# Product-key routing: decoding the picked ranks to key indices by an integer xor and a minimum, and an earlier hand-over of the low-part work to the vector engine

A Trainium2 kernel in raw Bass, reviewed for correctness before it was run.

## The reference

~~~python
import math
import jax, jax.numpy as jnp
from jax import lax
import numpy as np
D_MODEL = 2048
BATCH = 1
SEQ = 512
DEPTH = 1
P_DIM = 256
CONV_CH = 1024
CONV_WIDTH = 31
ATTN_HEADS = 8
ATTN_HEAD_DIM = 64
ATTN_V_DIM = 2 * ATTN_HEAD_DIM
Q_BLOCK = 128
N_BRANCHES = 2
PEER_HEADS = 8
PEER_N_KEYS = 128
PEER_N_EXPERTS = PEER_N_KEYS * PEER_N_KEYS
PEER_KEY_DIM = 256
PEER_HALF = PEER_KEY_DIM // 2
PEER_TOPK = 16
TOKEN_BLOCK = 128
LN_EPS = 1e-5
ALPHA = (2.0 * DEPTH) ** 0.25
BETA = (8.0 * DEPTH) ** -0.25
COL_CONV = 2 * CONV_CH
COL_Q = ATTN_HEADS * 2 * ATTN_HEAD_DIM
COL_K = ATTN_HEADS * 2 * ATTN_HEAD_DIM
COL_V = ATTN_HEADS * ATTN_V_DIM
COL_GATE = N_BRANCHES * D_MODEL
IN_COLS = COL_CONV + COL_Q + COL_K + COL_V + COL_GATE
SPLITS = (COL_CONV, COL_CONV + COL_Q, COL_CONV + COL_Q + COL_K, COL_CONV + COL_Q + COL_K + COL_V)
kernel_name = "hybrid_conv_diffattn_peer_deepnorm"
def lambda_init(layer_idx):
    return 0.8 - 0.6 * math.exp(-0.3 * layer_idx)
def layer_norm(x, g, b):
    xf = x.astype(jnp.float32)
    mu = jnp.mean(xf, axis=-1, keepdims=True)
    var = jnp.mean(jnp.square(xf - mu), axis=-1, keepdims=True)
    return ((xf - mu) * lax.rsqrt(var + LN_EPS)).astype(x.dtype) * g + b
def rms_norm(x, g):
    xf = x.astype(jnp.float32)
    ms = jnp.mean(jnp.square(xf), axis=-1, keepdims=True)
    return (xf * lax.rsqrt(ms + LN_EPS)).astype(x.dtype) * g
def alibi_slopes():
    return jnp.asarray(2.0 ** (-8.0 * np.arange(1, ATTN_HEADS + 1) / ATTN_HEADS), dtype=jnp.float32)
def conformer_conv(a, dw_w, dw_b, ln_g, ln_b, w_pw):
    h = a[..., :CONV_CH] * jax.nn.sigmoid(a[..., CONV_CH:])
    h = lax.conv_general_dilated(
        h, dw_w.astype(h.dtype), window_strides=(1,), padding=[(CONV_WIDTH - 1, 0)],
        dimension_numbers=('NWC', 'WIO', 'NWC'), feature_group_count=CONV_CH) + dw_b
    h = layer_norm(h, ln_g, ln_b)
    h = jax.nn.silu(h)
    return h @ w_pw
def diff_attention(q, k, v, lam, lam_init, subln_g, w_o, slopes):
    B, S, _ = q.shape
    nb = S // Q_BLOCK
    scale = ATTN_HEAD_DIM ** -0.5
    qb = q.reshape(B, nb, Q_BLOCK, ATTN_HEADS, 2, ATTN_HEAD_DIM).transpose(1, 0, 3, 4, 2, 5)
    kh = k.reshape(B, S, ATTN_HEADS, 2, ATTN_HEAD_DIM).transpose(0, 2, 3, 1, 4)
    vh = v.reshape(B, S, ATTN_HEADS, ATTN_V_DIM).transpose(0, 2, 1, 3)
    kpos = jnp.arange(S)
    def block(args):
        qblk, bi = args
        s = jnp.einsum('bhmqd,bhmkd->bhmqk', qblk, kh).astype(jnp.float32) * scale
        qpos = bi * Q_BLOCK + jnp.arange(Q_BLOCK)
        dist = qpos[:, None] - kpos[None, :]
        bias = -slopes[:, None, None] * dist.astype(jnp.float32)[None]
        s = jnp.where((dist >= 0)[None, None, None], s + bias[None, :, None], -jnp.inf)
        pr = jax.nn.softmax(s, axis=-1)
        a = pr[:, :, 0] - lam * pr[:, :, 1]
        return jnp.einsum('bhqk,bhkv->bhqv', a.astype(vh.dtype), vh)
    o = lax.map(block, (qb, jnp.arange(nb)))
    o = o.transpose(1, 0, 3, 2, 4).reshape(B, S, ATTN_HEADS, ATTN_V_DIM)
    o = rms_norm(o, subln_g) * (1.0 - lam_init)
    return o.reshape(B, S, ATTN_HEADS * ATTN_V_DIM) @ w_o
def peer(x, w_q, sub_keys, u_tab, v_tab):
    B, S, D = x.shape
    xt = x.reshape((B * S) // TOKEN_BLOCK, TOKEN_BLOCK, D)
    def block(xb):
        q = (xb @ w_q).reshape(TOKEN_BLOCK, PEER_HEADS, 2, PEER_HALF)
        s = jnp.einsum('thcd,hcnd->thcn', q, sub_keys).astype(jnp.float32)
        vals, idx = lax.top_k(s, PEER_TOPK)
        cand = vals[:, :, 0, :, None] + vals[:, :, 1, None, :]
        cand_ids = idx[:, :, 0, :, None] * PEER_N_KEYS + idx[:, :, 1, None, :]
        best, pos = lax.top_k(cand.reshape(TOKEN_BLOCK, PEER_HEADS, PEER_TOPK * PEER_TOPK), PEER_TOPK)
        ids = jnp.take_along_axis(cand_ids.reshape(TOKEN_BLOCK, PEER_HEADS, PEER_TOPK * PEER_TOPK), pos, axis=-1)
        g = jax.nn.softmax(best, axis=-1)
        u = u_tab[ids]
        v = v_tab[ids]
        h = jax.nn.gelu(jnp.einsum('td,thkd->thk', xb, u))
        w = (g * h.astype(jnp.float32)).astype(xb.dtype)
        return jnp.einsum('thk,thkd->td', w, v)
    return lax.map(block, xt).reshape(B, S, D)
def setup_inputs(seed: int = 0) -> dict:
    key = jax.random.key(seed)
    ks = jax.random.split(key, 32)
    f32 = jnp.float32
    L, D = DEPTH, D_MODEL
    def nrm(k, shape, scale):
        return jax.random.normal(k, shape, f32) * scale
    w_in = jnp.concatenate([
        nrm(ks[2], (L, D, COL_CONV), D ** -0.5),
        nrm(ks[3], (L, D, COL_Q + COL_K), D ** -0.5),
        nrm(ks[4], (L, D, COL_V), BETA * D ** -0.5),
        nrm(ks[5], (L, D, COL_GATE), D ** -0.5),
    ], axis=-1)
    return {
        "x": nrm(ks[0], (BATCH, SEQ, D), 1.0),
        "p": nrm(ks[1], (DEPTH, BATCH, SEQ, P_DIM), 1.0),
        "w_in": w_in,
        "b_gate": nrm(ks[6], (L, COL_GATE), 0.02),
        "conv_dw_w": nrm(ks[7], (L, CONV_WIDTH, 1, CONV_CH), CONV_WIDTH ** -0.5),
        "conv_dw_b": nrm(ks[8], (L, CONV_CH), 0.02),
        "conv_ln_g": 1.0 + nrm(ks[9], (L, CONV_CH), 0.02),
        "conv_ln_b": nrm(ks[10], (L, CONV_CH), 0.02),
        "conv_w_out": nrm(ks[11], (L, CONV_CH, D), BETA * CONV_CH ** -0.5),
        "attn_lambda_q1": nrm(ks[12], (L, ATTN_HEAD_DIM), 0.1),
        "attn_lambda_k1": nrm(ks[13], (L, ATTN_HEAD_DIM), 0.1),
        "attn_lambda_q2": nrm(ks[14], (L, ATTN_HEAD_DIM), 0.1),
        "attn_lambda_k2": nrm(ks[15], (L, ATTN_HEAD_DIM), 0.1),
        "attn_subln_g": 1.0 + nrm(ks[16], (L, ATTN_V_DIM), 0.02),
        "attn_w_o": nrm(ks[17], (L, COL_V, D), BETA * COL_V ** -0.5),
        "w_out": nrm(ks[18], (L, D, D), BETA * D ** -0.5),
        "ln1_g": 1.0 + nrm(ks[19], (L, D), 0.02),
        "ln1_b": nrm(ks[20], (L, D), 0.02),
        "peer_w_q": nrm(ks[21], (L, D, PEER_HEADS * PEER_KEY_DIM), D ** -0.5),
        "peer_sub_keys": nrm(ks[22], (L, PEER_HEADS, 2, PEER_N_KEYS, PEER_HALF), PEER_HALF ** -0.5),
        "peer_u": nrm(ks[23], (L, PEER_N_EXPERTS, D), D ** -0.5),
        "peer_v": nrm(ks[24], (L, PEER_N_EXPERTS, D), BETA),
        "ln2_g": 1.0 + nrm(ks[25], (L, D), 0.02),
        "ln2_b": nrm(ks[26], (L, D), 0.02),
        "ple_w_proj": nrm(ks[27], (L, P_DIM, D), BETA * P_DIM ** -0.5),
        "ple_w_gate": nrm(ks[28], (L, D, D), D ** -0.5),
        "ple_b_gate": nrm(ks[29], (L, D), 0.02),
    }
def reference(x, p, w_in, b_gate, conv_dw_w, conv_dw_b, conv_ln_g, conv_ln_b, conv_w_out,
              attn_lambda_q1, attn_lambda_k1, attn_lambda_q2, attn_lambda_k2, attn_subln_g, attn_w_o,
              w_out, ln1_g, ln1_b, peer_w_q, peer_sub_keys, peer_u, peer_v, ln2_g, ln2_b,
              ple_w_proj, ple_w_gate, ple_b_gate):
    B, S, D = x.shape
    slopes = alibi_slopes()
    for i in range(DEPTH):
        lam_init = lambda_init(i)
        proj = x @ w_in[i]
        a_conv, q, k, v, g_logits = jnp.split(proj, SPLITS, axis=-1)
        y_conv = conformer_conv(a_conv, conv_dw_w[i], conv_dw_b[i], conv_ln_g[i], conv_ln_b[i], conv_w_out[i])
        lam = (jnp.exp(jnp.sum(attn_lambda_q1[i] * attn_lambda_k1[i]).astype(jnp.float32))
               - jnp.exp(jnp.sum(attn_lambda_q2[i] * attn_lambda_k2[i]).astype(jnp.float32)) + lam_init)
        y_attn = diff_attention(q, k, v, lam, lam_init, attn_subln_g[i], attn_w_o[i], slopes)
        gates = jax.nn.sigmoid(g_logits + b_gate[i]).reshape(B, S, N_BRANCHES, D)
        mixed = gates[:, :, 0] * y_conv + gates[:, :, 1] * y_attn
        x = layer_norm(ALPHA * x + mixed @ w_out[i], ln1_g[i], ln1_b[i])
        x = layer_norm(ALPHA * x + peer(x, peer_w_q[i], peer_sub_keys[i], peer_u[i], peer_v[i]), ln2_g[i], ln2_b[i])
        e = p[i] @ ple_w_proj[i]
        x = x + jax.nn.sigmoid(x @ ple_w_gate[i] + ple_b_gate[i]) * e
    return x
_drawn_inputs = setup_inputs
def setup_inputs(seed=0):
    import zlib
    import numpy as np
    out = dict(_drawn_inputs(seed))
    spreads = {}
    factors = {'b_gate': 5.839,
     'conv_dw_b': 3.31,
     'conv_ln_g': 4.55,
     'conv_ln_b': 5.011,
     'attn_lambda_q2': 6.65,
     'attn_subln_g': 3.994,
     'ln2_g': 2.843,
     'ln2_b': 3.023,
     'ple_b_gate': 8.0}
    for name, (base, spread) in spreads.items():
        noise = np.random.default_rng([zlib.crc32(name.encode()), seed]).standard_normal(out[name].shape)
        drawn = base * np.exp(spread * noise) if base else spread * noise
        out[name] = __import__('jax').numpy.asarray(drawn.astype(out[name].dtype))
    for name, factor in factors.items():
        out[name] = (out[name] * factor).astype(out[name].dtype)
    return out
~~~

## The kernel before

This version passed the check below.

Parts that the change does not touch are left out, as marked.

~~~python
from contextlib import ExitStack
import concourse.bass as bass
from concourse import mybir
P = 128
F32 = mybir.dt.float32
F32R = mybir.dt.float32r
U32 = mybir.dt.uint32
ALU = mybir.AluOpType
ACT = mybir.ActivationFunctionType
AX = mybir.AxisListType
D = 2048
T = 512
TT = T // P
KD = D // P
CH = 1024
NH = 8
W = 31
NK = 128
TOPK = 16
PH = 8
ALPHA = 2.0 ** 0.25
LAM0 = 0.2
EPS = 1e-5
U1 = 8 * NH
U1T = 8
U2 = KD
U3 = KD
U4 = 2 * PH
U5 = 128
U6 = 128
U7 = 2
U8 = KD
B1 = 0
B1T = B1 + 2 * U1
B2 = B1T + 2 * U1T
B3 = B2 + 2 * U2
B4 = B3 + 2 * U3
B5 = B4 + 2 * U4
B6 = B5 + 2 * U5
B7 = B6 + 2 * U6
B8 = B7 + 2 * U7
NB = B8 + 2 * U8
NU = NB // 2
AHEAD = 4
FIRST_GATE_TAIL = 3 * NH
TD = T - P
NX = 32
TU = TD - NX
NJ = P // NX
NP = PH * TOPK
NRT = 6
PRE = 8
SOFT = 3
POST = PRE + 8 * NRT
RING = 4
NXP = NP // NJ
NUP = NXP + NP
N_TOP, N_REST = 4, 4
NCAND = N_TOP * TOPK + (TOPK - N_TOP) * N_REST
V_ROWS = [(0, 0, 0, 1, 2, 2, 2, 2), (1, 1, 1, 2, 1, 2, 1, 2), (1, 2, 1, 2, 1, 2, 1, 2), (1, 2, 1, 2, 1, 2, 1, 2),
          (1, 1, 1, 2, 1, 1, 1, 2), (1, 2, 1, 2, 1, 2, 1, 2), (1, 1, 1, 1, 0, 0, 0, 0)]
V_EARLY, V_LOOPED, V_EVE, V_LAST = 4, 4, 5, 6
V_PER = sum(V_ROWS[V_LOOPED])
V_START = [sum(sum(r) for r in V_ROWS[:n]) for n in range(V_EARLY + 1)]
V_START += [V_START[V_LOOPED] + 10 * V_PER]
V_START += [V_START[V_EVE] + sum(V_ROWS[V_EVE])]
assert V_START[V_LAST] + sum(V_ROWS[V_LAST]) == NUP
assert V_START[V_LOOPED] % 4 == 0 and 2 * V_PER % 4 == 0 and V_START[V_EARLY - 1] >= NXP
NTG = 24
TILE_DOTS = [j % 4 != 3 for j in range(32)]
POST_DOTS = [j % 5 != 4 and j < 20 for j in range(4 * (64 - POST))]
assert sum(TILE_DOTS) == NTG and NTG * NRT + sum(POST_DOTS) == NUP and NTG % RING == 0
assert NTG < NXP <= 2 * NTG
PUTS = 3 * NP
PUT_ROW = [6 + 150 * j // PUTS for j in range(PUTS)]
SUM_BLOCKS = 200
PUT_HEADS = [(a, h) for h in range(7) for a in (0, 1)]
PUT_HEADS += [(2, 0), (0, 7), (2, 1), (1, 7)] + [(2, h) for h in range(2, 8)]
PUT_ORDER = [(a, h * TOPK + k) for a, h in PUT_HEADS for k in range(TOPK)]
assert sorted(PUT_ORDER) == [(a, n) for a in range(TD // P) for n in range(NP)]
LEAD = 2
DVE_LO = B5 + 4 * PRE
C_BIAS, C_LNG, C_LNB, C_SLOPE, NCPAR = W, W + 1, W + 2, W + 3, W + 5
V_LN1G, V_LN1B, V_LN2G, V_LN2B, V_PLEB, V_BG, V_SUB = 0, 16, 32, 48, 64, 80, 112
NPV = 113
def build(nc, ws, xT, pT, cpar, pvec, lamT, keysT, u_tab, v_tab, out):
    out2 = out.rearrange("b t d -> (b t) d")
    gate_sp = nc.dram_tensor("gate_spill", (2 * KD, P, T), F32).ap()
    eg_sp = nc.dram_tensor("expert_spill", (NK, P, 2, TU), F32).ap()
    eg_flat = eg_sp.rearrange("k p c (t o) -> (k p c t) o", o=1)
    with ExitStack() as ctx:
        def sem(name):
            return ctx.enter_context(nc.semaphore(name))
        KB = 1024
        base = 16512
        size = 212832 - 64
        ctx.enter_context(nc.sbuf_tensor("arena", [P, size // 4], F32))
# ... lines 98 to 107 left out
        wlo = at("wlo", o_wlo, [P, 4, 1024], F32R)
        ahi = at("ahi", o_ahi, [P, KD, T], F32R)
        alo = at("alo", o_alo, [P, KD, T], F32R)
        xin = at("xin", o_r, [P, KD, T])
        oThi = at("oThi", o_r, [P, NH, T], F32R)
        oTlo = at("oTlo", o_r + 16 * KB, [P, NH, T], F32R)
        res = at("res", o_r, [P, KD, T])
        x1e = at("x1e", o_ahi, [P, KD, T])
        x1t = at("x1t", o_alo, [P, KD, T])
        urows = at("urows", o_s, [P, RING, D])
        vrows = at("vrows", o_alo, [P, RING, D])
        swhi = at("swhi", o_s, [P, NH, T], F32R)
        conv = at("conv", o_s + 16 * KB, [P, NH, T])
        swlo = at("swlo", o_s + 16 * KB, [P, NH, T], F32R)
        xwhi = [at(f"xwhi{i}", o, [P, 8, TU], F32R) for i, o in enumerate((o_s, o_ahi))]
        xwlo = [at(f"xwlo{i}", o + 12 * KB, [P, 8, TU], F32R) for i, o in enumerate((o_s, o_ahi))]
        yacc = at("yacc", o_s + 24 * KB, [P, D])
        yx = at("yx", o_ahi + 24 * KB, [P, D])
        eT = at("eT", o_s, [P, KD, T])
        c = [o_c]
        def small(name, shape, dt=F32):
            n = 4
            for s in shape[1:]:
                n *= s
            t = at(name, c[0], shape, dt)
            c[0] += (n + 31) // 32 * 32
            return t
        ident = small("ident", [P, P])
        ones = small("ones", [P, P])
        iota = small("iota", [P, NK])
        par = small("par", [P, NH, NCPAR])
        pv = small("pv", [P, NPV])
        lamv = small("lamv", [64, 4])
        lamp = small("lamp", [64, 2])
        lame = small("lame", [P, 2])
        nlam = small("nlam", [P, 1])
        sub8 = small("sub8", [P, 1])
        eps = small("eps", [P, 1])
        gcol = small("gcol", [P, TD // P])
        sel = small("sel", [P, NX])
        o_phase = c[0]
        glu = small("glu", [P, W - 1 + T])
        sg = small("sg", [P, T])
        sc = small("sc", [P, 2, T])
        aN = small("aN", [P, T])
        cur = small("cur", [P, NCPAR])
        nmx = small("nmx", [P, 2])
        sums = small("sums", [P, 2])
        rcp = small("rcp", [P, 2])
        rl = small("rl", [P, 1])
        ssq = small("ssq", [P, TT])
        rms = small("rms", [P, TT])
        rrms = small("rrms", [P, TT])
        assert c[0] <= o_phase + 12 * KB
        acc = sc[:, 0]
        o_after_ln = o_phase + 12 * KB
        c[0] = o_after_ln
        gout = small("gout", [P, 2, T])
        on = small("on", [P, T])
        oTf = small("oTf", [P, T])
        junk = small("junk", [P, P])
# ... lines 169 to 182 left out
        nrm = small("nrm", [P, 2, T])
        assert c[0] <= o_after_ln
        c[0] = o_after_ln
        gl = small("gl", [P, 2, 2, T])
        o_mt = c[0]
        mt = small("mt", [P, T])
        o_xr = c[0]
        xr = small("xr", [P, 2, T])
        msum = small("msum", [P, T])
        assert c[0] <= size
        keys = at("keys", o_after_ln, [P, 2 * PH, NK])
        c[0] = o_phase
        s4b = small("s4b", [P, TT, NK])
        cand = small("cand", [P, TT, NCAND])
        cand2 = small("cand2", [P, TT, NCAND])
        assert c[0] <= o_after_ln
        c[0] = o_after_ln + 8 * KB
        qs = small("qs", [P, 2, T])
        assert c[0] <= size
        c[0] = o_s
        top = small("top", [P, 2, TT, TOPK])
        topi = small("topi", [P, 2, TT, TOPK], U32)
        best = small("best", [P, TT, PH, TOPK])
        bnow = small("bnow", [P, TT, TOPK])
        pnow = small("pnow", [P, TT, TOPK], U32)
        gsum = small("gsum", [P, TT * PH])
        grcp = small("grcp", [P, TT * PH])
        assert c[0] <= o_s + 16 * KB
        c[0] = o_s + 16 * KB
        know = small("know", [P, 2, TT, PH, TOPK])
        bpos = small("bpos", [P, TT, PH, TOPK], U32)
        pick = small("pick", [P, 2, TT, PH, TOPK])
        gn = small("gn", [P, TT, PH, TOPK])
        pab = small("pab", [P, 4, 2 * NP], U32)
        assert c[0] <= o_c
        c[0] = o_after_ln
        pabf = small("pabf", [P, 4, 2 * NP])
        pij = small("pij", [P, 2, 2 * NP])
        term = small("term", [P, 2, 2 * NP])
        assert c[0] <= o_after_ln + 8 * KB
        c[0] = o_phase
        gd = small("gd", [P, NP])
        idf = small("idf", [P, NP])
        idx = small("idx", [P, NP], U32)
        hd = small("hd", [P, NP])
        xg = small("xg", [P, 2, NXP])
        hx = small("hx", [P, NXP])
        goff = small("goff", [P, TD // P, NP], U32)
        gval = small("gval", [P, TD // P, NP])
        o_route = c[0]
        gflat = small("gflat", [P, TD // P, NP])
        gone = small("gone", [P, TD // P, NP])
        same = small("same", [P, 3, NP])
        xsrc = small("xsrc", [P, 2, NP])
        c[0] = o_route
        hg = small("hg", [P, 2, 2, 2, TU])
        wt = small("wt", [P, 2, TU])
        o_route_end = c[0]
        c[0] = max(c[0], o_after_ln + 8 * KB)
        hst = small("hst", [P, 2, TU])
        msum2 = at("msum2", o_after_ln, [P, T])
        sqo = [sqe, at("sqo1", o_xr, [P, 2, T]), at("sqo2", o_after_ln + 4 * KB, [P, 2, T])]
        sqsum = [at("sqsum0", o_mt, [P, T]), at("sqsum1", o_mt, [P, T]), at("sqsum2", o_after_ln + 2 * KB, [P, T])]
        o_p = c[0]
        c[0] = o_p
        assert c[0] <= size
        c[0] = o_after_ln
        sig = small("sig", [P, 2, T])
        yT = small("yT", [P, 2, T])
# ... lines 252 to 257 left out
        ps = [ctx.enter_context(nc.psum_tensor(f"bank{i}", [P, T], F32)) for i in range(4)]
        quad = ctx.enter_context(nc.psum_tensor("quad", [P, D], F32))
# ... lines 260 to 345 left out
        def _(sp):
# ... lines 347 to 360 left out
            sp.wait_ge(const_ok, 1)
            with sp.Fori(0, NK // 4) as i:
                for s in range(2):
                    load_unit(2 * i + s, s)
                k4 = sp.snap(i * 4)
                sp.dma_start(eg_sp[bass.ds(k4, 4), :, 1].rearrange("k p t -> p k t"),
                             zero[:].unsqueeze(1).broadcast_to((P, 4, TU))).then_inc(zero_out, 16)
            with sp.Fori(NK // 4, (U1 + U1T) // 2) as i:
                for s in range(2):
                    load_unit(2 * i + s, s)
# ... lines 371 to 419 left out
                            sp.wait_ge(gelu_out[s], 16 * U5 // 2)
                    load_unit(g * 8 + (B6 // 2 + k), k % 2)
                    if k % 2 == 1 and k // 2 < hg_pairs:
                        sp.wait_ge(wt_ok, g * 8 + (8 + k + 1))
                        load_hg(sp.snap(g * 4 + (6 + k // 2)), k // 2 % 2)
            group_loads(0, first=True)
            with sp.Fori(1, 14) as g:
                group_loads(g)
            group_loads(14, hg_pairs=2)
            for k in range(8):
                load_unit(B6 // 2 + 15 * 8 + k, k % 2)
            with sp.Fori(0, (U7 + U8) // 2 - 1) as i:
                for s in range(2):
                    load_unit(2 * i + (B7 // 2 + s), s)
            for s in range(2):
                sp.wait_ge(out_done[s], 16 * KD // 2)
        @block.gpsimd
        def _(pool):
            nc.gpsimd.memset(ones[:], 1.0)
            nc.gpsimd.memset(eps[:], EPS)
            nc.gpsimd.memset(zero[:], 0.0)
            nc.gpsimd.iota(gcol[:], [[P, TD // P]], base=TU, channel_multiplier=1,
                           allow_small_or_imprecise_dtypes=True)
            nc.gpsimd.memset(ident[:], 0.0)
            nc.gpsimd.memset(glu[:, 0:W - 1], 0.0)
            nc.gpsimd.iota(iota[:], [[1, NK]], base=0, channel_multiplier=0,
                           allow_small_or_imprecise_dtypes=True)
            nc.gpsimd.iota(nd[:], [[1, T]], base=-(T - P), channel_multiplier=-1,
                           allow_small_or_imprecise_dtypes=True)
            pool.drain()
            nc.gpsimd.affine_select(out=ident[:], in_=ident[:], compare_op=ALU.not_equal, fill=1.0,
                                    base=0, pattern=[[-1, P]], channel_multiplier=1)
            nc.gpsimd.affine_select(out=nd[:], in_=nd[:], compare_op=ALU.is_ge, fill=-1e30,
                                    base=T - P, pattern=[[-1, T]], channel_multiplier=1)
            pool.drain().then_inc(const_ok, 1)
            def lo_part(b, s):
                pool.wait_ge(hi_done, b + 1)
                nc.gpsimd.tensor_tensor(wlo[:, s], raw[:, s // 2, s % 2], whi[:, s].bitcast(F32),
                                        ALU.subtract).then_inc(lo_done, 1)
            def lo_parts(first, n):
                with pool.Fori(0, n // 4) as i:
                    for s in range(4):
                        lo_part(4 * i + (first + s), s)
            def sum_squares(i, n):
                for k in range(1, n, 2):
                    pool.wait_ge(ln[i]["sqr"], k + 1)
                    this = sqo[i][:, k // 2 % 2]
                    if k == 1:
                        ad = nc.gpsimd.tensor_copy(sqsum[i][:], this)
                    else:
                        pool.drain()
                        ad = nc.gpsimd.tensor_tensor(sqsum[i][:], sqsum[i][:], this, ALU.add)
                    ad.then_inc(ln[i]["sqr_sum"], 1)
            def spread_picks():
                pool.wait_ge(xsrc_ok, 1)
                for j in range(NJ):
                    pool.dma_start(xg[j * NX:(j + 1) * NX], xsrc[P - NX:P, :, j * NXP:(j + 1) * NXP]
                                   ).then_inc(xg_in, 16)
            def put_gate(a, n):
                if n == 0:
                    pool.wait_ge(zero_out, 16 * NK // 4)
                if n % TOPK == 0 and n:
                    pool.wait_ge(put[a], 16 * n)
                here = slice(0, min(P, TU - a * P))
                nc.gpsimd.indirect_dma_start(
                    eg_flat, bass.IndirectOffsetOnAxis(ap=goff[here, a, n:n + 1], axis=0),
                    gval[here, a, n:n + 1], None).then_inc(put[a], 16)
            def put_gates(n):
                these = [j for j in range(PUTS) if PUT_ROW[j] == n]
# ... lines 489 to 492 left out
            def gather_u():
                for n in range(NUP):
                    if n >= RING:
                        pool.wait_ge(rows_used, n - RING + 1)
                    if n == RING // 2:
                        pool.wait_ge(offs_ok, 1)
                    at_col = xg[:, 0, n:n + 1].bitcast(U32) if n < NXP else idx[:, n - NXP:n - NXP + 1]
                    nc.gpsimd.indirect_dma_start(
                        urows[:, n % RING], None, u_tab,
                        bass.IndirectOffsetOnAxis(ap=at_col, axis=0)).then_inc(rows_in[n % RING], 16)
                    put_gates(n)
            def first_gates():
                for a in range(TD // P):
                    pool.wait_ge(put[a], 16 * NP)
                for s in range(2):
                    pool.wait_ge(gelu_out[s], 16 * 6)
# ... lines 509 to 513 left out
            def gather_v():
                pool.wait_ge(blk_done, B6)
                for n in range(NUP):
                    if n >= RING:
                        pool.wait_ge(rows_used, NUP + n - RING + 1)
                    at_col = xg[:, 0, n:n + 1].bitcast(U32) if n < NXP else idx[:, n - NXP:n - NXP + 1]
                    nc.gpsimd.indirect_dma_start(
                        vrows[:, n % RING], None, v_tab,
                        bass.IndirectOffsetOnAxis(ap=at_col, axis=0)).then_inc(rows_in[n % RING], 16)
            lo_parts(0, B4 + AHEAD)
# ... lines 524 to 535 left out
        def _(pe):
            def three(ps_out, hi, lo, xh, xl, first, last):
                pe.matmul(ps_out, hi, xh, start=first, stop=False)
                pe.matmul(ps_out, hi, xl, start=False, stop=False)
                return pe.matmul(ps_out, lo, xh, start=False, stop=last)
            def one_block(b, s, bank, half, wait_x=None, n=T):
                pe.wait_ge(lo_done, b + 1)
                for k in range(8):
                    kk = 8 * half + k
                    if wait_x is not None:
                        pe.wait_ge(wait_x, kk + 1)
                    t = slice(k * P, (k + 1) * P)
# ... lines 548 to 615 left out
            def head(h, first=False):
                for n in range(16):
                    if n % 2 == 0:
                        pe.wait_ge(evac1, 8 * h + n // 2 + 1)
                    one_block(16 * h + n, n % 4, n // 2 % 2, n % 2,
                              wait_x=x_pair if first and n < 2 else None)
                    if n == 4:
                        scores(h, 0)
# ... lines 624 to 677 left out
            def out_unit(j, s, first=False):
                if not first:
                    pe.wait_ge(res_ok, j - 1)
                for half in range(2):
                    one_block(2 * j + (B3 + half), 2 * s + half, s, half,
                              wait_x=mix_ok if first and s == 0 else None)
            pe.wait_ge(evac2, U2)
            out_unit(0, 0, first=True)
# ... lines 686 to 817 left out
        def _(act):
            def hi_part(b, s, unit=None):
                nxt = b + AHEAD
                act.wait_ge(blk_done, b + 1)
# ... lines 822 to 825 left out
            def norm_squares(i, n, src):
                act.activation(std[:, 0:1], eps[:], ACT.Sqrt)
                for k in range(n):
# ... lines 829 to 831 left out
                    elif k >= 4:
                        act.wait_ge(ln[i]["sqr_sum" if k % 2 else "sqr_used"], k // 2 - 1)
                    to = sqe[:, k % 2] if i == 0 else (sqo[i] if k % 2 else sqe)[:, k // 2 % 2]
                    act.activation(to, src[:, k], ACT.Square).then_inc(ln[i]["sqr"], 1)
                act.wait_ge(ln[i]["sqr_used"], 1 if i == 0 else n // 2 + 1)
                act.activation(std[:], ps_o[:], ACT.Sqrt, bias=eps[:], scale=1.0 / (n * P)
                               ).then_inc(ln[i]["std_ok"], 1)
            def norm_affine(i, n, dst, hi, func, gain, bias, between=None):
                for k in range(n):
                    if between is not None:
# ... lines 842 to 970 left out
            act.copy(x1e[:, :, TD:T].rearrange("p k (j t) -> p k j t", j=NJ),
                     res[:, :, TU:TD].unsqueeze(2).broadcast_to((P, KD, NJ, NX))).then_inc(x1e_ok, 1)
            expert_step(0, first=True)
            act.wait_ge(x1e_full, 1)
# ... lines 975 to 1057 left out
        def _(dve):
# ... lines 1059 to 1074 left out
            def attention_weights(h, b):
# ... lines 1076 to 1082 left out
                dve.drain()
                dve.tensor_reduce(nmx[:], sc[:, :, 0:n], AX.X, ALU.max, negate=True).then_inc(max_ok, 1)
                dve.wait_ge(exp_ok, 4 * h + b + 1)
                dve.reciprocal(rcp[:], sums[:])
# ... lines 1087 to 1093 left out
                dve.scalar_tensor_tensor(aN[:, 0:n], sc[:, 0, 0:n], rcp[:, 0:1], sc[:, 1, 0:n],
                                         ALU.mult, ALU.add).then_inc(a_ok, 1)
            def o_low(h):
                dve.wait_ge(oT_hi, h + 1)
                dve.tensor_tensor(oTlo[:, h], oTf[:], oThi[:, h].bitcast(F32), ALU.subtract
                                  ).then_inc(oT_lo, 1)
            def head(h, first=False):
# ... lines 1101 to 1118 left out
                if first:
                    dve.tensor_copy(msum[:], conv[:, h])
                else:
                    dve.tensor_tensor(msum[:], msum[:], conv[:, h], ALU.add)
                dve.wait_ge(rms_ok, h + 1)
                dve.reciprocal(rrms[:], rms[:])
                dve.drain()
                dve.tensor_tensor(on[:].rearrange("p (a b) -> p a b", a=TT),
                                  ps_o[:].rearrange("p (a b) -> p a b", a=TT),
                                  rrms[:].unsqueeze(2).broadcast_to((P, TT, P)), ALU.mult
                                  ).then_inc(on_ok, 1)
            head(0, first=True)
# ... lines 1131 to 1133 left out
            def norm(i, n, src, after):
                dve.drain().then_inc(ln[i]["sum"], 1)
                dve.wait_ge(ln[i]["mean"], 1)
                for k in range(n):
                    dve.scalar_tensor_tensor(src[:, k], ps_x[:], -1.0 / (n * P), src[:, k],
                                             ALU.mult, ALU.add).then_inc(ln[i]["cent"], 1)
                if i == 0:
                    for k in range(n):
                        dve.wait_ge(ln[i]["sqr"], k + 1)
                        if k == 0:
                            ad = dve.tensor_copy(sqsum[0][:], sqe[:, 0])
                        else:
                            dve.drain()
                            ad = dve.tensor_tensor(sqsum[0][:], sqsum[0][:], sqe[:, k % 2], ALU.add)
                        ad.then_inc(ln[i]["sqr_sum"], 1)
                dve.wait_ge(ln[i]["std_ok"], 1)
# ... lines 1150 to 1160 left out
            def after_conv(k):
                dve.tensor_tensor(swlo[:, k], conv[:, k], swhi[:, k].bitcast(F32), ALU.subtract
                                  ).then_inc(ln[0]["lo_ok"], 1)
            norm(0, NH, conv, after_conv)
            dve.wait_ge(zero_out, 16 * NK // 4)
            with dve.Fori(0, U2 // 2) as i:
                for s in range(2):
# ... lines 1168 to 1171 left out
                    dve.drain()
                    dve.tensor_tensor(mt[:], gl[:, s, 0], gl[:, s, 1], ALU.add)
                    dve.drain()
                    dve.tensor_copy(ahi[:, 2 * i + s], mt[:])
                    dve.drain()
                    dve.tensor_tensor(alo[:, 2 * i + s], mt[:], ahi[:, 2 * i + s].bitcast(F32),
                                      ALU.subtract).then_inc(mix_ok, 1)
            def residual_pair(i, first=False):
                for s in range(2):
                    dve.wait_ge(xr_in[s], 16 * i + 16)
                    dve.wait_ge(blk_done, 4 * i + (B3 + 2 * s + 2))
                    dve.scalar_tensor_tensor(res[:, 2 * i + s], xr[:, s], ALPHA, ps[s][:],
                                             ALU.mult, ALU.add).then_inc(res_ok, 1)
                    dve.drain()
                    if first and s == 0:
                        dve.tensor_copy(msum[:], res[:, 0])
                    else:
                        dve.tensor_tensor(msum[:], msum[:], res[:, 2 * i + s], ALU.add)
            residual_pair(0, first=True)
            with dve.Fori(1, U3 // 2) as i:
                residual_pair(i)
            def after_ln1(k):
                dve.tensor_tensor(alo[:, k], res[:, k], ahi[:, k].bitcast(F32), ALU.subtract
                                  ).then_inc(ln[1]["lo_ok"], 1)
            norm(1, KD, res, after_ln1)
            def best16(vals, idx, a, b, free=None):
                for t in range(TT):
                    dve.max(vals[:, t, 0:8], a[:, t])
                dve.drain()
                for t in range(TT):
                    dve.max_index(idx[:, t, 0:8], vals[:, t, 0:8], a[:, t])
                    mr = dve.match_replace(b[:, t], vals[:, t, 0:8], a[:, t], -3e38)
                if free is not None:
                    mr.then_inc(free, 1)
                dve.drain()
# ... lines 1207 to 1212 left out
            def add_pairs(first, n, m):
                at = first * TOPK
                dve.tensor_tensor(cand[:, :, at:at + n * m].rearrange("p t (a b) -> p t a b", a=n),
                                  top[:, 0, :, first:first + n].unsqueeze(3).broadcast_to((P, TT, n, m)),
                                  top[:, 1, :, 0:m].unsqueeze(2).broadcast_to((P, TT, n, m)), ALU.add)
            with dve.Fori(0, PH) as h:
                for cc in range(2):
                    dve.wait_ge(sc_full, 2 * h + cc + 1)
                    dve.tensor_copy(gsum[:, 0:1], ps_s[cc][:, 0:1])
                    best16(top[:, cc], topi[:, cc], ps_s[cc][:].rearrange("p (a k) -> p a k", a=TT), s4b, free=sc_free)
                dve.tensor_copy(know[:, 0, :, h], topi[:, 0])
                dve.tensor_copy(know[:, 1, :, h], topi[:, 1])
                add_pairs(0, N_TOP, TOPK)
                add_pairs(N_TOP, TOPK - N_TOP, N_REST)
                dve.drain()
                best16(bnow, pnow, cand, cand2)
                dve.tensor_copy(best[:, :, h], bnow[:])
                dve.tensor_copy(bpos[:, :, h], pnow[:])
            dve.drain()
            rows = best[:].rearrange("p t h k -> p (t h) k")
            grows = gn[:].rearrange("p t h k -> p (t h) k")
            dve.tensor_tensor(grows, rows, rows[:, :, 0:1].broadcast_to((P, TT * PH, TOPK)), ALU.subtract
                              ).then_inc(soft_in, 1)
            def decode(t):
                tiles = slice(t, t + 2)
                pos = bpos[:, tiles].rearrange("p t h k -> p (t h k)")
                dve.tensor_scalar(pab[:, 0], pos, 4, None, ALU.logical_shift_right)
                dve.tensor_scalar(pab[:, 1], pos, TOPK - 1, None, ALU.bitwise_and)
                dve.tensor_scalar(pab[:, 2], pos, 2, None, ALU.logical_shift_right)
                dve.tensor_scalar(pab[:, 3], pos, N_REST - 1, None, ALU.bitwise_and)
                dve.drain()
                dve.tensor_copy(pabf[:], pab[:])
                dve.drain()
                dve.tensor_scalar(pij[:, 0], pabf[:, 2], float(N_TOP * TOPK // N_REST), None, ALU.is_ge)
                dve.tensor_scalar(pabf[:, 2], pabf[:, 2], float(N_TOP * TOPK // N_REST - N_TOP), None, ALU.subtract)
                dve.drain()
                dve.tensor_tensor(pabf[:, 2:4], pabf[:, 2:4], pabf[:, 0:2], ALU.subtract)
                dve.drain()
                dve.tensor_tensor(pabf[:, 2:4], pabf[:, 2:4], pij[:, 0:1].broadcast_to((P, 2, 2 * NP)), ALU.mult)
                dve.drain()
                dve.tensor_tensor(pij[:], pabf[:, 0:2], pabf[:, 2:4], ALU.add)
                dve.drain()
                for i in range(TOPK):
                    for cc in range(2):
                        this = pick[:, cc, tiles].rearrange("p t h k -> p (t h) k")
                        dve.scalar_tensor_tensor(
                            this if i == 0 else term[:, cc].rearrange("p (r k) -> p r k", k=TOPK),
                            pij[:, cc].rearrange("p (r k) -> p r k", k=TOPK), float(i),
                            know[:, cc, tiles].rearrange("p t h k -> p (t h) k")[:, :, i:i + 1]
                            .broadcast_to((P, 2 * PH, TOPK)), ALU.is_equal, ALU.mult)
                    dve.drain()
                    if i:
                        for cc in range(2):
                            this = pick[:, cc, tiles].rearrange("p t h k -> p (t h k)")
                            dve.tensor_tensor(this, this, term[:, cc], ALU.add)
                        dve.drain()
            decode(2)
            dve.wait_ge(soft_exp, 1)
            dve.tensor_reduce(gsum[:], grows, AX.X, ALU.add)
            dve.drain()
            dve.reciprocal(grcp[:], gsum[:])
            dve.drain()
            dve.tensor_tensor(grows, grows, grcp[:].unsqueeze(2).broadcast_to((P, TT * PH, TOPK)), ALU.mult)
            dve.drain()
            i1n, i2n = pick[:, 0], pick[:, 1]
            mine = TU // P
            assert TU % P == P - NX and mine == 2
            dve.scalar_tensor_tensor(idf[:], i1n[:, mine].rearrange("p h k -> p (h k)"), float(NK),
                                     i2n[:, mine].rearrange("p h k -> p (h k)"), ALU.mult, ALU.add)
            dve.tensor_copy(xsrc[:, 1], gn[:, mine].rearrange("p h k -> p (h k)"))
            dve.drain()
            dve.tensor_copy(xsrc[:, 0].bitcast(U32), idf[:])
            dve.drain().then_inc(xsrc_ok, 1)
            last = TT - 1
            dve.scalar_tensor_tensor(idf[:], i1n[:, last].rearrange("p h k -> p (h k)"), float(NK),
                                     i2n[:, last].rearrange("p h k -> p (h k)"), ALU.mult, ALU.add)
            dve.drain()
            dve.tensor_copy(idx[:], idf[:])
            dve.tensor_copy(gd[:], gn[:, last].rearrange("p h k -> p (h k)"))
            dve.drain()
            decode(0)
            dense = slice(0, TD // P)
            dve.scalar_tensor_tensor(gflat[:].rearrange("p a n -> p (a n)"),
                                     i2n[:, dense].rearrange("p a h k -> p (a h k)"), float(NK),
                                     i1n[:, dense].rearrange("p a h k -> p (a h k)"), ALU.mult, ALU.add)
            dve.tensor_copy(gone[:].rearrange("p a n -> p (a n)"),
                            gn[:, dense].rearrange("p a h k -> p (a h k)"))
            dve.drain()
            for a in range(TD // P):
                dve.tensor_scalar(gflat[:, a], gflat[:, a], 2.0 * TU, gcol[:, a:a + 1], ALU.mult, ALU.add)
            dve.drain()
            dve.tensor_copy(goff[:].rearrange("p a n -> p (a n)"), gflat[:].rearrange("p a n -> p (a n)"))
            dve.drain().then_inc(offs_ok, 1)
            dve.wait_ge(xg_in, 16 * NJ)
            def lo_part(b, s):
                dve.wait_ge(hi_done, b + 1)
                dve.tensor_tensor(wlo[:, s], raw[:, s // 2, s % 2], whi[:, s].bitcast(F32),
                                  ALU.subtract).then_inc(lo_done, 1)
            def dot(n, m, s):
                dve.wait_ge(rows_in[s], 16 * m + 16)
                rows = urows[:, s].rearrange("p (k d) -> p k d", k=KD)
                tokens = x1t[:, :, TD:T] if n % 2 else quad[:].rearrange("p (k d) -> p k d", k=KD)
                dve.scalar_tensor_tensor(rows, rows, 1.0, tokens, ALU.mult, ALU.mult,
                                         accum_out=hd[:, bass.ds(n, 1)]).then_inc(rows_used, 1)
# ... lines 1317 to 1323 left out
            def sum_gate(j):
                a, n = PUT_ORDER[j]
                here = slice(0, n // TOPK * TOPK + TOPK)
                dve.scalar_tensor_tensor(same[:, j % 3, here], gflat[:, a, here], gflat[:, a, n:n + 1], gone[:, a, here],
                                         ALU.is_equal, ALU.mult, accum_out=gval[:, a, n:n + 1]
                                         ).then_inc(sum_ok, 1)
            def sum_gates(block):
                dve.drain()
                for j in range(PUTS * block // SUM_BLOCKS, min(PUTS, PUTS * (block + 1) // SUM_BLOCKS)):
                    sum_gate(j)
            def expert_tile(t, extra=False):
                n = 0
                def next_dot():
                    nonlocal n
                    if extra and NTG * t + n < NXP:
                        extra_dot(NTG * t + n)
                    else:
                        dot(NTG * t + (n - NXP), NTG // RING * t + n // RING, n % RING)
                    n += 1
# ... lines 1343 to 1368 left out
            def weights_product(g, k, ahead=False):
                s = k // 2 % 2
                dve.drain()
                if ahead:
                    dve.wait_ge(hg_first[s], g * 32 + 16 * (k // 4 + 1))
                else:
                    dve.wait_ge(hg_in[s], g * 32 + 16 * (k // 4 - 2))
                dve.tensor_tensor(wt[:, k % 2], hg[:, s, k % 2, 0], hg[:, s, k % 2, 1], ALU.mult).then_inc(wt_ok, 1)
            def weights_low(g, k, q):
                dve.wait_ge(cast_ok, g * 8 + (k - 7))
                dve.tensor_tensor(xwlo[q][:, k], wt[:, k % 2], xwhi[q][:, k].bitcast(F32), ALU.subtract
                                  ).then_inc(w_ok, 1)
            def weights_here(k):
# ... lines 1382 to 1384 left out
                dve.drain()
                dve.tensor_tensor(xwlo[0][:, k], wt[:, k % 2], xwhi[0][:, k].bitcast(F32), ALU.subtract
                                  ).then_inc(w_ok, 1)
            def add_rows(r, m, s):
                dve.drain()
                dve.wait_ge(rows_in[s], 16 * m + (16 + 16 * NUP // RING))
                w = hd[:, bass.ds(r - NXP, 1)]
                dve.scalar_tensor_tensor(yacc[:], vrows[:, s], w, yacc[:], ALU.mult, ALU.add
                                         ).then_inc(rows_used, 1)
            def add_early(r):
# ... lines 1395 to 1398 left out
                if n == 0:
                    dve.tensor_scalar(y[:], rows, w, None, ALU.mult).then_inc(rows_used, 1)
                else:
                    dve.scalar_tensor_tensor(y[:], rows, w, y[:], ALU.mult, ALU.add).then_inc(rows_used, 1)
                if r == NXP - 1:
                    dve.drain().then_inc(yx_ok, 1)
# ... lines 1405 to 1409 left out
            dve.wait_ge(blk_done, B6)
            dve.tensor_reduce(sel[:], ident[:].rearrange("p (j t) -> p t j", t=NX), AX.X, ALU.add).then_inc(sel_ok, 1)
            dve.wait_ge(hd_gelu, 1)
            dve.tensor_tensor(hd[:], hd[:], gd[:], ALU.mult)
            def add_values(g, q, kind, i=0):
# ... lines 1415 to 1421 left out
                for u in range(8):
# ... lines 1423 to 1461 left out
                    if last and u == 4:
                        dve.wait_ge(p_in, 16)
                        dve.tensor_copy(phi[:], pin[:])
                        dve.drain()
                        dve.tensor_tensor(plo[:], pin[:], phi[:].bitcast(F32), ALU.subtract).then_inc(p_ok, 1)
                    if last and u == 6:
                        dve.wait_ge(yacc_full, 1)
# ... lines 1469 to 1487 left out
            with dve.Fori(0, U8 // 2) as i:
                for s in range(2):
                    dve.wait_ge(evac8, 2 * i + s + 1)
                    dve.tensor_tensor(sig[:, s], sig[:, s], eT[:, 2 * i + s], ALU.mult)
                    dve.drain()
                    dve.tensor_tensor(yT[:, s], sig[:, s], res[:, 2 * i + s], ALU.add).then_inc(y_ok, 1)
def kernel(**inputs):
    import numpy as np
# ... lines 1496 to 1536 left out
    args = [nc.dram_tensor(n, x.shape, F32, kind="ExternalInput").ap() for n, x in arrays.items()]
    args.append(nc.dram_tensor("y", (1, T, D), F32, kind="ExternalOutput").ap())
# ... lines 1539 to 1542 left out
~~~

## The change

The routing step must turn each picked position into two ranks, and each rank into the key index stored in `know`. The old code ran sixteen compare-multiply passes with fifteen accumulations. The new code tags each of the sixteen entries with its own rank times 128 on top of 2^23, xors the bits with the wanted rank times 128, and takes the smallest result as a float, so only the matching entry keeps a zero tag. With routing shorter, `PRE` falls from 8 to 5, so the vector engine takes over the expert steps' low parts sooner.

~~~diff
--- before.py
+++ after.py
@@ -48,14 +48,15 @@
 TU = TD - NX
 NJ = P // NX
 NP = PH * TOPK
 NRT = 6
-PRE = 8
+PRE = 5
 SOFT = 3
 POST = PRE + 8 * NRT
 RING = 4
 NXP = NP // NJ
 NUP = NXP + NP
+ABOVE = 2.0 ** 23
 N_TOP, N_REST = 4, 4
 NCAND = N_TOP * TOPK + (TOPK - N_TOP) * N_REST
 V_ROWS = [(0, 0, 0, 1, 2, 2, 2, 2), (1, 1, 1, 2, 1, 2, 1, 2), (1, 2, 1, 2, 1, 2, 1, 2), (1, 2, 1, 2, 1, 2, 1, 2),
           (1, 1, 1, 2, 1, 1, 1, 2), (1, 2, 1, 2, 1, 2, 1, 2), (1, 1, 1, 1, 0, 0, 0, 0)]
@@ -134,8 +135,9 @@
             return t
         ident = small("ident", [P, P])
         ones = small("ones", [P, P])
         iota = small("iota", [P, NK])
+        place = small("place", [P, TOPK])
         par = small("par", [P, NH, NCPAR])
         pv = small("pv", [P, NPV])
         lamv = small("lamv", [64, 4])
         lamp = small("lamp", [64, 2])
@@ -216,10 +218,11 @@
         pab = small("pab", [P, 4, 2 * NP], U32)
         assert c[0] <= o_c
         c[0] = o_after_ln
         pabf = small("pabf", [P, 4, 2 * NP])
-        pij = small("pij", [P, 2, 2 * NP])
-        term = small("term", [P, 2, 2 * NP])
+        two = small("two", [P, 2 * NP])
+        c[0] = o_after_ln
+        apart = small("apart", [P, NP, TOPK], U32)
         assert c[0] <= o_after_ln + 8 * KB
         c[0] = o_phase
         gd = small("gd", [P, NP])
         idf = small("idf", [P, NP])
@@ -446,8 +449,9 @@
                            allow_small_or_imprecise_dtypes=True)
             nc.gpsimd.iota(nd[:], [[1, T]], base=-(T - P), channel_multiplier=-1,
                            allow_small_or_imprecise_dtypes=True)
             pool.drain()
+            nc.gpsimd.tensor_scalar(place[:], iota[:, 0:TOPK], float(NK), ABOVE, ALU.mult, ALU.add)
             nc.gpsimd.affine_select(out=ident[:], in_=ident[:], compare_op=ALU.not_equal, fill=1.0,
                                     base=0, pattern=[[-1, P]], channel_multiplier=1)
             nc.gpsimd.affine_select(out=nd[:], in_=nd[:], compare_op=ALU.is_ge, fill=-1e30,
                                     base=T - P, pattern=[[-1, T]], channel_multiplier=1)
@@ -1242,31 +1246,38 @@
                 dve.tensor_scalar(pab[:, 3], pos, N_REST - 1, None, ALU.bitwise_and)
                 dve.drain()
                 dve.tensor_copy(pabf[:], pab[:])
                 dve.drain()
-                dve.tensor_scalar(pij[:, 0], pabf[:, 2], float(N_TOP * TOPK // N_REST), None, ALU.is_ge)
+                dve.tensor_scalar(two[:], pabf[:, 2], float(N_TOP * TOPK // N_REST), None, ALU.is_ge)
                 dve.tensor_scalar(pabf[:, 2], pabf[:, 2], float(N_TOP * TOPK // N_REST - N_TOP), None, ALU.subtract)
                 dve.drain()
                 dve.tensor_tensor(pabf[:, 2:4], pabf[:, 2:4], pabf[:, 0:2], ALU.subtract)
                 dve.drain()
-                dve.tensor_tensor(pabf[:, 2:4], pabf[:, 2:4], pij[:, 0:1].broadcast_to((P, 2, 2 * NP)), ALU.mult)
-                dve.drain()
-                dve.tensor_tensor(pij[:], pabf[:, 0:2], pabf[:, 2:4], ALU.add)
-                dve.drain()
-                for i in range(TOPK):
+                dve.tensor_tensor(pabf[:, 2:4], pabf[:, 2:4], two[:].unsqueeze(1).broadcast_to((P, 2, 2 * NP)), ALU.mult)
+                dve.drain()
+                dve.tensor_tensor(pabf[:, 0:2], pabf[:, 0:2], pabf[:, 2:4], ALU.add)
+                dve.drain()
+                dve.tensor_scalar(pabf[:, 0:2], pabf[:, 0:2], float(NK), None, ALU.mult)
+                dve.drain()
+                pij = pab[:, 0:2]
+                dve.tensor_copy(pij, pabf[:, 0:2])
+                dve.drain()
+                for a in range(2):
                     for cc in range(2):
-                        this = pick[:, cc, tiles].rearrange("p t h k -> p (t h) k")
-                        dve.scalar_tensor_tensor(
-                            this if i == 0 else term[:, cc].rearrange("p (r k) -> p r k", k=TOPK),
-                            pij[:, cc].rearrange("p (r k) -> p r k", k=TOPK), float(i),
-                            know[:, cc, tiles].rearrange("p t h k -> p (t h) k")[:, :, i:i + 1]
-                            .broadcast_to((P, 2 * PH, TOPK)), ALU.is_equal, ALU.mult)
-                    dve.drain()
-                    if i:
-                        for cc in range(2):
-                            this = pick[:, cc, tiles].rearrange("p t h k -> p (t h k)")
-                            dve.tensor_tensor(this, this, term[:, cc], ALU.add)
+                        row = (P, PH, TOPK, TOPK)
+                        dve.tensor_tensor(
+                            apart[:].rearrange("p (h k) i -> p h k i", k=TOPK),
+                            pij[:, cc, a * NP:a * NP + NP].rearrange("p (h k) -> p h k", k=TOPK).unsqueeze(3).broadcast_to(row),
+                            know[:, cc, t + a].bitcast(U32).unsqueeze(2).broadcast_to(row), ALU.bitwise_xor)
                         dve.drain()
+                        dve.tensor_reduce(pick[:, cc, t + a].rearrange("p h k -> p (h k)"), apart[:].bitcast(F32),
+                                          AX.X, ALU.min)
+                dve.drain()
+                dve.tensor_scalar(pick[:, :, tiles], pick[:, :, tiles], ABOVE, None, ALU.subtract)
+                dve.drain()
+            k = know[:].rearrange("p c t h k -> p (c t h) k")
+            dve.tensor_tensor(k, k, place[:].unsqueeze(1).broadcast_to((P, 2 * TT * PH, TOPK)), ALU.add)
+            dve.drain()
             decode(2)
             dve.wait_ge(soft_exp, 1)
             dve.tensor_reduce(gsum[:], grows, AX.X, ALU.add)
             dve.drain()
~~~

## The check

The check is the build for the chip, then a run in the instruction-level simulator with its race detector on. The run must end, and the outputs must be finite and agree with the reference within bounds. The ways it can end:

A. it passes
B. a data race: two accesses to the same memory (SBUF, PSUM or DRAM) that nothing orders, a PSUM bank conflict among them
C. a semaphore race: a wait that different increments can meet, or an increment or clear that is not ordered with a wait and can change what the wait sees
D. deadlock or hang: instructions wait on each other for ever, whether the build finds the cycle, the simulator stops, or the run times out
E. NaN or inf turns up in an output or on the way
F. wrong values: finite, but they differ from the reference by more than the check allows
G. a read of memory that was never written or still holds another tile's data, or an access out of bounds
H. the build refuses the kernel: no space, an operand or instruction that the hardware rules do not allow, or a check of the builder such as low-precision accumulation
I. the chip stops the program with an error

## The review, before the run

**Numerics of the lookup.** `place` is `iota*128 + 2^23`, so after the in-place add `know` holds 2^23 + 128·i + id with id ≤ 127. The largest value is 2^23 + 2047. All are exact in fp32, with bits 0x4B000000 + 128·i + id. `pij` is 128·r as U32, from the exact floats 0 to 1920. The xor gives 0x4B000000 + 128·(i^r) + id. Read as fp32, the match is at most 2^23 + 127 and every other entry is at least 2^23 + 128. `ALU.min` therefore picks the match, and subtracting `ABOVE` is exact. There is no NaN pattern. Both xor inputs and the output are U32, and the Trainium skill's page on DVE scalar operands and raw-bit mode calls xor exact on the 32-bit lane.

**Ranks.** For positions of 64 and up, `pos>>2` runs 16 to 27, and minus 12 gives 4 to 15. The arithmetic is unchanged and now ends in `pabf[:, 0:2]`.

**Indices.** `pij[:, cc, a*NP:a*NP+NP]` is tile t+a in (h k) order. `know[:, cc, t + a]` is repeated over k, and the reduction runs over i. The tag is added once to all 64 rows, before `decode(2)` and `decode(0)`. Each pair of tiles is untagged once.

**Overlay.** `apart` is 128·16·4 = 8192 bytes on `pabf` (4096) and `two` (1024). It ends exactly at the asserted 8 KB, the same extent as the old `pabf`, `pij` and `term`. The last `pabf` read is the copy to `pij`, with a drain before the first xor. `pij` lies in `pab`, above `o_s + 16 KB`. Row slots 0 and 1 cover only the lower half of `o_s`, and slot 2 waits for `offs_ok`.

**Ordering inside DVE.** Each xor is drained before its reduction, and the reductions are drained before the subtraction. The next xor overwrites `apart` after the reduction reads it, with no drain. That is a same-engine write after read. The version that passed has the same pattern: `is_ge` reads `pabf[:, 2]` and the next instruction writes it. The `know` writes are drained after the head loop.

**`place`.** Pool writes it after the drain that completes `iota`. The following drain raises `const_ok`, which DVE itself awaits in its setup, so its much later read is ordered. It adds 64 bytes. The `gl`/`mt`/`xr`/`msum` block needs 16384 bytes. Assuming 176 KB of large buffers before `o_c`, about 16736 bytes were available there, so it should still fit; the offsets themselves are not shown.

**`PRE` = 5.** B5 = 240 and `DVE_LO` = 260, a multiple of four, so slot numbering holds. From B4+4 = 212 Pool would have 48 blocks, twelve whole trips. `POST` = 53 leaves 44 trailing blocks. `POST_DOTS` still has 16 dots, all below j = 20, and 24·6 + 16 = 160 = `NUP`. The 200 sum blocks end at trailing block 7 as before, so sums, puts and gathers keep their relative order.

**Waits.** `SOFT` = 3 stays below 5, so ACT reaches the softmax on Pool's blocks: three steps plus four blocks ahead is 16 of 20. DVE waits `xg_in` before its first low part. Provided Pool finishes its low parts before `spread_picks`, increments of `lo_done` from the two engines do not mix. `first_gates` needs six gelu stores per slot and is defined to run after the row gathers, well past step six.

**Dimensions.** The xor uses three free dimensions, as `add_pairs` already does in `tensor_tensor`. The final `tensor_scalar` on `pick[:, :, tiles]` has four (2, 2, 8, 16), more than any other visible vector instruction. The last three are contiguous and fold to (2, 256), and the skill's SBUF page describes operands by a 4-D layout.

Least trust: that four-dimensional `tensor_scalar`, then the hidden uses of `PRE`.

A 0.68, B 0.05, C 0.02, D 0.06, E 0.01, F 0.07, G 0.02, H 0.08, I 0.01

Forecast: A.

## The result

The version failed with a data race.

~~~text
RaceCondition: Single-core race (core 0)
WRITE(apart_136) without proper synchronization with prior op READ(apart_136) which is DVE instruction #1286, but this WRITE is only synchronized with DVE instructions through #1285.
Prior Instruction I-12738 : DVE TensorReduce out=[dt.float32@pick_131_set+256:[[1024, 128], [1, 128]]] in=[dt.float32@apart_136_set:[[2048, 128], [16, 128], [1, 16]]] op=AluOpType.min axis=AxisListType.X 
Current Instruction I-12739 : DVE TensorTensor out=[dt.uint32@apart_136_set:[[2048, 128], [1, 2048]]] in=[dt.uint32@pab_133_set+256:[[1024, 128], [1, 128], [0, 16]], dt.uint32@know_129_set+768:[[1024, 128], [16, 8], [0, 16], [1, 16]]] op=AluOpType.bitwise_xor 
~~~

## The repair

A later version passed the same check. Against the failing version:

~~~diff
--- before.py
+++ after.py
@@ -1265,19 +1265,19 @@
                     for cc in range(2):
                         row = (P, PH, TOPK, TOPK)
                         dve.tensor_tensor(
                             apart[:].rearrange("p (h k) i -> p h k i", k=TOPK),
                             pij[:, cc, a * NP:a * NP + NP].rearrange("p (h k) -> p h k", k=TOPK).unsqueeze(3).broadcast_to(row),
                             know[:, cc, t + a].bitcast(U32).unsqueeze(2).broadcast_to(row), ALU.bitwise_xor)
                         dve.drain()
                         dve.tensor_reduce(pick[:, cc, t + a].rearrange("p h k -> p (h k)"), apart[:].bitcast(F32),
                                           AX.X, ALU.min)
-                dve.drain()
+                        dve.drain()
                 dve.tensor_scalar(pick[:, :, tiles], pick[:, :, tiles], ABOVE, None, ALU.subtract)
                 dve.drain()
             k = know[:].rearrange("p c t h k -> p (c t h) k")
             dve.tensor_tensor(k, k, place[:].unsqueeze(1).broadcast_to((P, 2 * TT * PH, TOPK)), ALU.add)
             dve.drain()
             decode(2)
             dve.wait_ge(soft_exp, 1)
             dve.tensor_reduce(gsum[:], grows, AX.X, ALU.add)
             dve.drain()
~~~

## Why

**The lines.** Every trip of the new lookup uses one scratch buffer, `apart`. Within a trip the order is xor into `apart`, `dve.drain()`, then `dve.tensor_reduce(pick[:, cc, t + a]..., apart[:].bitcast(F32), AX.X, ALU.min)`. The next trip then starts with an xor that writes all of `apart` again. The next `dve.drain()` in the text stands outside both loops, so nothing separates a trip's reduction from the following trip's xor.

**The trip.** `pick` holds 2·4·8·16 = 1024 elements per partition, with 512 per `cc` and 128 per token tile. The reduction writes `pick_131_set+256`, which is `cc` = 0 and tile 2. That is `decode(2)` with `a` = 0 and `cc` = 0, the first trip.

The current xor reads `pab_133_set+256`, the second row of `pij`, and `know_129_set+768` = 512 + 256, which is `cc` = 1 and tile 2. So it belongs to the second trip. The checker stopped at the first hand-over of `apart`.

**The message.** The reduction is DVE instruction #1286. The xor is known to be ordered only after DVE instructions "through #1285". The drain between the first xor and the reduction accounts for that: it covers what came before it, and nothing later covers the reduction. The labels I-12738 and I-12739 are consecutive, which agrees with the code: no drain or wait stands between the two. The hazard is a write after a read on a single engine. No wrong value was reported.

There are four trips per `decode`, so three such hand-overs in each call and six in the two calls. Between the calls there are drains. The five later hand-overs were not reached.

**The repair.** It is one moved line. The `dve.drain()` after the loops is indented into the inner loop, directly after the reduction. Every reduction is now complete before the next xor is issued. The drain of the last trip still stands between the four writes of `pick` and the `tensor_scalar` that subtracts `ABOVE`, so that ordering is kept. This adds real ordering and does not merely quiet the check.

Nothing else differs between the failing version and the one that passed. `PRE` = 5, the tags in `place`, the integer xor, the four-dimensional `tensor_scalar` and the 8 KB overlay all remain and passed the check. None of them had to change.

**Not settled.** An undrained write after a read also exists in `decode` before the lookup: the `is_ge` instruction reads `pabf[:, 2]`, and the next instruction subtracts in place on it. That pair passed in the version before. In the failing version it runs before the reported pair and drew no report.

The two pairs differ in several ways. The accepted one has two `tensor_scalar` instructions over the same 256 elements, and the second reads what it overwrites. The reported one has a reduction followed by a `tensor_tensor` that reads nothing from `apart`. Which difference the checker goes by is not shown.

## On a chip

Harm on a chip is neither shown nor ruled out. The Trainium skill's page "VectorE: DVE Perf Modes" draws the next instruction as issuing after the last input is consumed, and its measured failures without a semaphore are reads after writes, not a write after a read. The same page says that an instruction that is not held starts earlier, so it gives no guarantee for this order.

## The review in hindsight

The review found the exact place and then closed it wrongly: "The next xor overwrites `apart` after the reduction reads it, with no drain." It continued: "The version that passed has the same pattern: `is_ge` reads `pabf[:, 2]` and the next instruction writes it."

It assumed that this accepted write after a read vouches for the new one. The pairs are not alike. The precedent is two `tensor_scalar` instructions over the same elements, the second working in place. The new pair is a reduction and then an unrelated full overwrite of the buffer.

The nearer precedent was in the removed lines. In the old loop, the adds read `term`, and a `dve.drain()` followed them before the next trip wrote `term` again. That drain also ordered the accumulation in `pick`, but it separated reader and overwriter on every trip that read `term`. The new code reuses `apart` on every trip and has no drain between a trip's reduction and the next trip's xor; the drain placed after the reductions stands outside the loops. Comparing where the drain stood would have shown the gap.

The doubt then got 0.05 for B, and the least trust went to the four-dimensional `tensor_scalar`, which passes.

## What to carry to other kernels

When a loop in raw code reuses one scratch buffer, check both edges of each trip: producer to reader, and reader to the next trip's producer, even when one engine runs all of it. A drain placed after the loop orders the readers against what follows the loop, but comes too late to order one trip's reader against the next trip's writer. When a loop is rewritten, ask what each old drain separated and find its successor. One undrained pair that a checker accepted does not clear another pair with different instructions and access patterns.
